# A change to a kernel

A Trainium2 kernel in raw Bass. Each change is traced through the code before it is run; then its result is given, and at the end why.

## The inputs

From the reference program:

~~~python
D_MODEL = 1024
BATCH = 1
SEQ = 1024
DEPTH = 1
EXPAND = 2
D_INNER = EXPAND * D_MODEL
D_CONV = D_INNER // 2
D_RET = D_INNER - D_CONV
RET_HEADS = 4
RET_QK_DIM = 256
RET_V_DIM = D_RET // RET_HEADS
CONV_WIDTH = 31
CHUNK = 128
ROPE_BASE = 10000.0
NORM_EPS = 1e-6
N_IN = 3 * D_CONV + 2 * RET_HEADS * RET_QK_DIM + 2 * D_RET
_first_inputs = first_inputs
_narrow_inputs = first_inputs
CHUNK_2 = 64
D_MIX = D_MODEL
HEAD_DIM = 64
GROUP_W = D_MIX // 4
A_GROUPS = GROUP_W // HEAD_DIM
A_BLOCK = 128
B_HEADS = GROUP_W // HEAD_DIM
B_PREV_CHUNKS = 8
B_BAND = (B_PREV_CHUNKS + 1) * CHUNK_2
REL_CLIP = 128
C_HEADS = GROUP_W // HEAD_DIM
IDX_HEADS = 8
IDX_DIM = 64
TOPK_MAX = 256
Q_BLOCK = 128
T5_BUCKETS = 32
T5_MAX_DIST = 128
N_MEM = 256
M_HEADS = GROUP_W // HEAD_DIM
DEEPNORM_ALPHA = (2 * DEPTH) ** 0.25
DEEPNORM_BETA = (8 * DEPTH) ** -0.25
LN_EPS = 1e-5
D_IN = sum(SPLITS)
_first_inputs_2 = second_inputs
_narrow_inputs_2 = second_inputs
CHUNK_3 = 64
D_FF = 2816
def setup_inputs(seed=0):
    out = dict(first_inputs(seed))
    for name, value in second_inputs(seed + 1).items():
        if name != "x":
            out[name + "_2"] = value
    for name, value in third_inputs(seed + 2).items():
        if name != "x":
            out[name + "_3"] = value
    return out
def setup_inputs(seed=0):
    import zlib
    import numpy as np
    out = dict(_drawn_inputs(seed))
    spreads = {}
    factors = {}
    for name, (base, spread) in spreads.items():
        noise = np.random.default_rng([zlib.crc32(name.encode()), seed]).standard_normal(out[name].shape)
        drawn = base * np.exp(spread * noise) if base else spread * noise
        out[name] = __import__('jax').numpy.asarray(drawn.astype(out[name].dtype))
    for name, factor in factors.items():
        out[name] = (out[name] * factor).astype(out[name].dtype)
    return out
~~~

## The kernel

This version passes the check below. Parts that the changes do not touch are left out, as marked.

~~~python
from contextlib import ExitStack
import numpy as np
import concourse.bass as bass
from concourse import mybir
F32 = mybir.dt.float32
F32R = mybir.dt.float32r
I32 = mybir.dt.int32
ACT = mybir.ActivationFunctionType
ALU = mybir.AluOpType
AXX = mybir.AxisListType.X
P = 128
S = 1024
# ... lines 13 to 26 left out
FT = D_FF // P
LEVELS = 7
POOL_WINDOWS = (2, 4, 8, 16)
# ... lines 30 to 32 left out
COL = {}
# ... lines 34 to 44 left out
        self.eng, self.sem, self.n = eng, sem, 0
# ... lines 46 to 56 left out
def build(nc, a, out):
    top = ExitStack()
    held = []
    def sem(name):
        held.append(nc.alloc_semaphore(name))
        return held[-1]
# ... lines 63 to 66 left out
    def at(kb, name, shape, dt=F32):
        size = 4 * int(np.prod(shape[1:]))
        assert kb * 1024 + size <= 206 * 1024, (name, kb, size)
        return nc.alloc_sbuf_tensor_at(name, shape, dt, offset=17 * 1024 + int(kb * 1024))
    with top:
# ... lines 72 to 100 left out
        ada_mod = [at(kb, f"ada_mod{j}", [P, KT, HALF]) for j, kb in enumerate((52, 68, 85, 101))]
        ada_sum = [at(kb, f"ada_sum{j}", [P, HALF]) for j, kb in enumerate((181, 183, 201, 203))]
# ... lines 103 to 143 left out
        def open_scalar(act):
# ... lines 145 to 164 left out
            for half, tiles in enumerate(((0, 2), (4, 6, 7))):
# ... lines 166 to 305 left out
        def multiply_split(pe, parts, rhs, n, split, done, free, base, evac_base, pairs=(0, 1)):
            with pe.Fori(0, n // len(pairs)) as i:
                for j, pr in enumerate(pairs):
# ... lines 309 to 327 left out
        v_mm, trig_in, rot_step = sem("v_mm"), sem("trig_in"), sem("rot_step")
# ... lines 329 to 331 left out
        csum, sqsum, inv = conv_acc, rot2, rot1
        sq = [qk_st[:, 2, :], qk_st[:, 3, :], sig[:]]
        csum_ok, mu_mm, cent_ok, sq_ok, sqsum_ok, sq_mm, std_ok, inv_ok, scaled_ok, act_ok = (sem("ln_" + x) for x in (
            "csum", "mu", "cent", "sq", "sqsum", "sqmm", "std", "inv", "scaled", "act"))
# ... lines 336 to 424 left out
        def first_tensor(pe):
            for n in range(2, N_JOBS):
                pe.wait_ge(job_lo, n + 1)
                if is_row(n):
                    m = n - V0
                    for t in range(TT):
# ... lines 431 to 436 left out
                        if m % KT == KT - 1:
                            last.then_inc(v_mm, 1)
                    if m % KT == KT - 1:
                        pe.wait_ge(v_mm, (m // KT + 1) * TT)
# ... lines 441 to 466 left out
        def first_scalar(act):
# ... lines 468 to 473 left out
            for n in range(N_JOBS):
# ... lines 475 to 495 left out
                elif n < G0:
                    m = n - V0
                    if m % KT == KT - 1:
                        for t in range(TT):
                            act.wait_ge(v_mm, m // KT * TT + t + 1)
# ... lines 501 to 519 left out
                if n == G0 + 9:
                    act.wait_ge(sq_mm, 1)
                    nc.scalar.activation(inv[:], flat(pair[3]), ACT.Sqrt, bias=eps6[:]).then_inc(std_ok, 1)
# ... lines 523 to 527 left out
        def first_vector(dve):
# ... lines 529 to 563 left out
            def deviation():
                dve.wait_ge(std_ok, 1)
                nc.vector.reciprocal(inv[:], inv[:]).then_inc(inv_ok, 1)
            def scale():
                dve.wait_ge(inv_ok, 1)
                for k in range(KT):
                    nc.vector.tensor_tensor(cT[:, k, :], cT[:, k, :], inv[:], ALU.mult).then_inc(scaled_ok, 1)
# ... lines 571 to 642 left out
        rs = at(205.375, "rs", [P, 4, HEADS])
# ... lines 644 to 741 left out
            def transposes(c):
                pe.wait_ge(on_ok, HEADS * (c + 1))
                if c + 1 < TT - 1:
                    pe.wait_ge(kd_ok, HEADS * (c + 2))
                else:
                    pe.wait_ge(ot_ok, KT * c)
                for j in range(KT):
                    last = nc.tensor.transpose(pair[0][:, j // 4, j % 4 * P:(j % 4 + 1) * P],
                                               onorm[:, j // 2, j % 2 * P:(j % 2 + 1) * P], ident[:])
                last.then_inc(ot_mm, 1)
# ... lines 752 to 781 left out
        def ret_scalar(act):
# ... lines 783 to 801 left out
            for c in range(TT):
# ... lines 803 to 805 left out
                nc.scalar.activation(rs[:, 1, :], rs[:, 0, :], ACT.Sqrt, bias=eps6[:]).then_inc(rstd_ok, 1)
# ... lines 807 to 819 left out
        def ret_vector(dve):
# ... lines 821 to 834 left out
            for c in range(TT):
# ... lines 836 to 843 left out
                chain.then(nc.vector.tensor_tensor(rs[:, 3, :], mv[:, :, 1], dec[:, 0:HEADS], ALU.mult))
                nc.vector.tensor_tensor(rs[:, 0, :], rs[:, 3, :], dec[:, 0:HEADS], ALU.mult).then_inc(var_ok, 1)
# ... lines 846 to 852 left out
                chain.then(nc.vector.reciprocal(rs[:, 2, :], rs[:, 1, :]))
                chain.then(nc.vector.tensor_tensor(rs[:, 2, :], rs[:, 2, :], dec[:, 0:HEADS], ALU.mult))
                if c:
                    dve.wait_ge(ot_mm, c)
                for h in range(HEADS):
                    o = pair[2][:, h // 2, h % 2 * RET_DK:(h % 2 + 1) * RET_DK]
                    nc.vector.tensor_scalar(onorm[:, h, :], o, mv[:, h, 0:1], rs[:, 2, h:h + 1], ALU.subtract,
# ... lines 860 to 885 left out
        def project_out(tag, lhs, w_tile, w_order, w_loads, res_src, xt, tmp, small, g_bc, b_bc, g_src, b_src, dst,
# ... lines 887 to 911 left out
            def run_sync(sp):
                for i, (to, src, _) in enumerate(w_loads):
# ... lines 914 to 927 left out
            def run_tensor(pe, tail=()):
                def transposes(t):
                    pe.wait_ge(h_ok, t + 1)
                    if t > raw_from:
                        pe.wait_ge(raw_ok, t - raw_from)
                    elif t:
                        pe.wait_ge(lo_ok if parts else tr_ok, t)
                    for k in range(KT):
                        last = nc.tensor.transpose(pair[2][:, k // 4, k % 4 * P:(k % 4 + 1) * P],
                                                   xt[:, t % ring, k * P:(k + 1) * P], ident[:])
                    last.then_inc(tr_mm, 1)
# ... lines 939 to 946 left out
                for n, k in enumerate(w_order):
# ... lines 948 to 960 left out
                for t in range(2, TT):
                    pe.wait_ge(res_ok, t - 1)
                    for h in range(2):
                        for n, k in enumerate(w_order):
# ... lines 965 to 1063 left out
        def first_parts(pool, early, own, raw_w, w_parts, raw_x, x_parts, x_ready):
            chain = Count(pool, own)
            ones = ones_col[:].broadcast_to([P, D])
            for i, (raw, (high, low)) in enumerate(zip(raw_w + [raw_x], w_parts + [x_parts])):
# ... lines 1068 to 1076 left out
        xo = [at(kb, f"xo{i}", [P, D]) for i, kb in enumerate((169, 173, 177))]
# ... lines 1078 to 1091 left out
        o1_mm, gate_ok, res_ok, sq_done, rms_ok, rr_ok, rms_x, bn_ok, bnv_ok, sd_ok, cent_ok2, rv_ok, h_ok, tr_mm, tr_ok = (
            sem("o1_" + x) for x in ("mm", "gate", "res", "sq", "rms", "rr", "rmsx", "bn", "var", "sd", "cent", "rv",
                                     "h", "tr", "trok"))
# ... lines 1095 to 1097 left out
        N_STEPS, NEW = len(O_GROUPS) * NK, NK - 2
# ... lines 1099 to 1165 left out
        def out_tensor(pe):
            def transposes(t):
                pe.wait_ge(h_ok, t + 1)
                if t and t < TT - 1:
                    pe.wait_ge(h2_lo_ok, t)
                for k in range(KT):
                    last = nc.tensor.transpose(tr_bank(t, k // 4)[:, k % 4 * P:(k % 4 + 1) * P],
                                               xo[t % 3][:, k * P:(k + 1) * P], ident[:])
                last.then_inc(tr_mm, 1)
            for n in range(N_STEPS):
# ... lines 1176 to 1183 left out
                for j, t in enumerate(O_GROUPS[g]):
# ... lines 1185 to 1220 left out
        def out_scalar(act):
# ... lines 1222 to 1248 left out
            for g, tokens in enumerate(O_GROUPS):
                at0 = NEW * (g + 1)
                highs(at0 + 2)
# ... lines 1252 to 1254 left out
                for j, t in enumerate(tokens):
# ... lines 1256 to 1260 left out
                    if j == 1:
                        highs(at0 + 3)
                act.wait_ge(sq_done, tokens[-1] + 1)
                nc.scalar.activation(sd1, ssq, ACT.Sqrt, bias=eps6[:], scale=1.0 / D).then_inc(rms_ok, 1)
                highs(at0 + 6)
# ... lines 1266 to 1269 left out
                for j, t in enumerate(tokens):
                    highs(at0 + 12 + j)
# ... lines 1272 to 1275 left out
        def out_vector(dve):
# ... lines 1277 to 1317 left out
            for g, tokens in enumerate(O_GROUPS):
                at0 = NEW * (g + 1)
                if g:
                    for j, t in enumerate(O_GROUPS[g - 1]):
                        out_lows(dve, NEW * g + 12 + j)
                        low_part(t)
                out_lows(dve, at0 + 2)
                add(0, tokens[0])
                out_lows(dve, at0 + 2)
                for j, t in enumerate(tokens[1:]):
                    add(j + 1, t)
                out_lows(dve, at0 + 3)
# ... lines 1330 to 1334 left out
                for j, t in enumerate(tokens):
                    normalize(j, t)
                    out_lows(dve, at0 + 4 + j)
                for j, t in enumerate(tokens):
                    center(j, t)
                    if j == 1:
                        out_lows(dve, at0 + 7)
# ... lines 1342 to 1344 left out
                for j, t in enumerate(tokens):
                    finish(j, t)
                    out_lows(dve, at0 + 8 + j)
# ... lines 1348 to 1355 left out
        reached = [at(kb, f"reached{t}", [P, (t + 1) * P], mybir.dt.uint8) for t, kb in ((6, 19.0625), (7, 14.5))]
# ... lines 1357 to 1381 left out
        ch_part_lo = [at(kb, f"ch_lo{i}", [P, KT, P], F32R) for i, kb in enumerate((5, 9, 201))]
        ch_part_hi = [at(kb, f"ch_hi{i}", [P, KT, P], F32R) for i, kb in enumerate((177, 104, 108, 176.5, 180.5))]
# ... lines 1384 to 1388 left out
        corner_set, counts_ok, step_ok, cand_ok, thr_ok, tie_step, reach_ok, sums_ok = (sem("top_" + x) for x in (
            "corner", "counts", "step", "cand", "thr", "tie", "reach", "sums"))
# ... lines 1391 to 1403 left out
        FILL_STEPS, WIDE = 2 * KT + KT * TT, next(n for n, (t, g) in enumerate(logits) if t == 4)
# ... lines 1405 to 1581 left out
        def mix_scalar(act):
# ... lines 1583 to 1595 left out
            def sums(first, end):
                for b in range(first, end):
                    for i, t in enumerate((7, 6)):
# ... lines 1599 to 1613 left out
            for n, (t, g) in enumerate(logits):
# ... lines 1615 to 1652 left out
        def mix_vector(dve):
# ... lines 1654 to 1692 left out
            def count(n, t, least, op):
                w, at0 = (t + 1) * P, (counts_upto(n) if n else 0) + t - 2
                if at0 >= 2:
                    dve.wait_ge(counts_ok, at0 - 1)
# ... lines 1697 to 1699 left out
            for n, o in enumerate(QB):
# ... lines 1701 to 1713 left out
            for n, (t, g) in enumerate(logits):
# ... lines 1715 to 1721 left out
                    dve.wait_ge(acc_ok, n)
                    nc.vector.scalar_tensor_tensor(sc, relu[:, n % 2, 0:w], iws[:, t, g:g + 1], sc, ALU.mult,
                                                   ALU.add).then_inc(acc_ok, 1)
                if n == ROW_LOW_AT:
                    row_low(1, 0)
                for t in range(TT):
                    if n == ROW_PIECE_AT[t]:
                        row_evacuation(1, t)
            dve.wait_ge(acc_ok, len(logits))
            for t in range(2, TT):
                last = nc.vector.memset(choice[0:64, SC_AT[t] + t * P + 64:SC_AT[t] + (t + 1) * P], 0.98 * LOWEST)
            last.then_inc(corner_set, 1)
            dve.wait_ge(corner_set, 1)
            found, room = top_f[:, 0, :], top_f[:, 1, :]
            thr, cand, step = top_i[:, 0, :], top_i[:, 1, :], top_i[:, 2, :]
            for t in range(2, TT):
                count(0, t, 0.0, ALU.is_ge)
            dve.wait_ge(counts_ok, 6)
            nc.vector.tensor_scalar(thr, found, TOPK - 0.5, 1.0, ALU.is_ge, ALU.subtract).then_inc(thr_ok, 1)
            dve.wait_ge(thr_ok, 1)
            nc.vector.tensor_scalar(cand, thr, 1 << 30, None, ALU.bitwise_xor).then_inc(cand_ok, 1)
            for n in range(31):
                bit = 30 - n
                dve.wait_ge(cand_ok, n + 1)
                for t in (7, 6):
                    nc.vector.tensor_scalar(reached[t - 6][:], scores(t), cand[:, t - 2:t - 1].bitcast(F32), None,
                                            ALU.is_ge).then_inc(reach_ok, 1)
                for t in range(2, 6):
                    count(n + 1, t, cand[:, t - 2:t - 1].bitcast(F32), ALU.is_ge)
                dve.wait_ge(counts_ok, counts_upto(n + 2))
                dve.wait_ge(sums_ok, 2 * (n + 1))
                nc.vector.tensor_scalar(step, found, TOPK - 0.5, float(1 << bit), ALU.is_ge, ALU.mult).then_inc(step_ok, 1)
                dve.wait_ge(step_ok, n + 1)
                dve.wait_ge(thr_ok, n + 1)
                if bit:
                    nc.vector.scalar_tensor_tensor(cand, thr, 1 << (bit - 1), step, ALU.bitwise_xor,
                                                   ALU.bitwise_xor).then_inc(cand_ok, 1)
                nc.vector.tensor_tensor(thr, thr, step, ALU.bitwise_xor).then_inc(thr_ok, 1)
                if n == 8:
                    gate_statistics()
                if n == 22:
                    gate_norm()
                if n in (27, 28):
                    gate_product(n - 27)
            dve.wait_ge(thr_ok, 32)
            for t in range(2, TT):
                count(32, t, thr[:, t - 2:t - 1].bitcast(F32), ALU.is_gt)
            dve.wait_ge(counts_ok, counts_upto(32) + 6)
            nc.vector.tensor_scalar(room, found, -1.0, float(TOPK), ALU.mult, ALU.add).then_inc(tie_step, 1)
            for n in range(TIES_AHEAD):
                tie_operation(dve, n)
        def tie_operation(dve, n):
            t, i = 2 + n // 6, n % 6
            sc, x = choice[:, SC_AT[t]:SC_AT[t] + (t + 1) * P], tie[:, 0:(t + 1) * P]
            least, room = top_i[:, 0, t - 2:t - 1].bitcast(F32), top_f[:, 1, t - 2:t - 1]
            dve.wait_ge(tie_step, n + 1)
            if i == 0:
                nc.vector.tensor_scalar(x, sc, least, None, ALU.is_equal).then_inc(tie_step, 1)
            elif i == 1:
                nc.vector.tensor_tensor_scan(out=x, data0=ones_col[:].broadcast_to([P, (t + 1) * P]), data1=x, initial=0.0,
                                             op0=ALU.mult, op1=ALU.add).then_inc(tie_step, 1)
            elif i == 2:
                nc.vector.tensor_scalar(x, x, room, None, ALU.is_le).then_inc(tie_step, 1)
            elif i == 3:
                nc.vector.scalar_tensor_tensor(x, sc, least, x, ALU.is_ge, ALU.mult).then_inc(tie_step, 1)
            elif i == 4:
                nc.vector.scalar_tensor_tensor(sc, sc, least, x, ALU.is_gt, ALU.max).then_inc(tie_step, 1)
            else:
                nc.vector.tensor_scalar(sc, sc, 1.0, -NEG, ALU.subtract, ALU.mult).then_inc(tie_step, 1)
        bias_b = [at(201, "bias_b0", [P, 2, BAND]), at(46, "bias_b1", [P, 2, BAND])]
        T5_NEAR = 4 * P
        t5 = at(84, "t5", [P, HEADS, T5_NEAR])
        t5_far = at(92, "t5_far", [P, HEADS])
        w_o2 = at(116, "w_o2", [P, KT, D])
        w_o2_ahead = [at(kb, f"w_o2_{k}", [P, D]) for k, kb in ((6, 180), (7, 201))]
        w_o2_hi = [at(kb, f"w_o2_hi{k}", [P, D], F32R) for k, kb in enumerate((36, 40, 24, 28, 32, 16, 20, 44))]
        w_o2_lo = at(116, "w_o2_lo", [P, KT, D], F32R)
        x2_first = [at(13 + i, f"x2_first{i}", [P, 2 * P], F32R)[:] for i in range(2)]
        def w_o2_tile(k):
            return w_o2_ahead[k - 6][:] if k >= 6 else w_o2[:, k, :]
# ... lines 1802 to 1808 stand in the diff
        def row_values(name):
            at0 = R2[name][0]
            return lambda kt, h: row2[:, kt, at0 + h * 64:at0 + (h + 1) * 64]
        s_x, pt_x = at(36, "s_x", [P, 4, BAND]), at(5, "pt_x", [P, 4, BAND])
        s_c, pt_c = at(100, "s_c", [P, 4, S]), at(20, "pt_c", [P, 4, S])
        group_m = {"q": chan("mq"), "gate": chan("mg"), "out": 6, "span": lambda t: (0, 2), "bias": None, "mask": None,
                   "keys": lambda h: kmT[64 * (h % 2):64 * (h % 2) + 64, h // 2, :],
                   "v": lambda kt, h: vm[:, kt, h * 64:(h + 1) * 64], "s": s_x, "pt": pt_x}
        group_b = {"q": chan("bq"), "gate": chan("bg"), "out": 2, "span": lambda t: (max(0, t - 4), min(t + 1, 5)),
                   "bias": lambda h, t, w: bias_b[h // 2][:, h % 2, BAND - w:BAND], "mask": lambda t: None,
                   "keys": chan_keys("bk"), "v": row_values("bv"), "s": s_x, "pt": pt_x}
        group_c = {"q": chan("cq"), "gate": chan("cg"), "out": 4, "span": lambda t: (0, t + 1),
                   "bias": lambda h, t, w: t5[:, h, T5_NEAR - min(w, 2 * P if t >= 4 else w):T5_NEAR],
                   "mask": lambda t: choice[:, SC_AT[t]:SC_AT[t] + (t + 1) * P] if t >= 2 else None,
                   "keys": chan_keys("ck"), "v": row_values("cv"), "s": s_c, "pt": pt_c}
        at_items = [(g, t, p) for g in (group_m, group_b, group_c) for t in range(TT) for p in range(2)]
        N_ITEMS, FIRST_B, FIRST_C = len(at_items), 2 * TT, 4 * TT
        def width(n):
            return at_items[n][0]["span"](at_items[n][1])[1] * P
        units = []
        last_unit = []
        for n in range(N_ITEMS):
            tiles = width(n) // P
            for hh in range(2):
                units += [(n, hh, k0, min(4, tiles - k0)) for k0 in range(0, tiles, 4)]
            last_unit.append(len(units))
        units_of = [[u for u in range(len(units)) if units[u][0] == n] for n in range(N_ITEMS)]
        t_bank = [pair[2][:, 0, :], pair[2][:, 1, :]]
        biased = [0]
        for n in range(N_ITEMS):
            biased.append(biased[-1] + (2 if at_items[n][0]["bias"] else 0))
# ... lines 1840 to 1847 stand in the diff
            return pair[3][:, m % 2, 0:P]
        def rep_slot(m):
            return pair[3][:, m % 2, P:2 * P]
        def score_banks(n):
            if width(n) > HALF:
                return (0, 1)
            return (n % 2,)
        def free_when(n):
            users = [m for m in range(n) if set(score_banks(m)) & set(score_banks(n))]
            return users[-1] if users else None
        def score_view(n, hh):
            b = score_banks(n)
            return flat(pair[hh])[:, b[0] * HALF:b[0] * HALF + width(n)]
        def attend_sync(sp):
            sp.wait_ge(ch_mm, N_CH)
            sp.dma_start(bias_b[1][:], a["bias_b"][:, 2:4, :]).then_inc(at_bias[1], 16)
            sp.dma_start(bias_b[0][:], a["bias_b"][:, 0:2, :]).then_inc(at_bias[0], 16)
            sp.wait_ge(a_mixed, 2)
            sp.dma_start(t5[:], a["bias_c"]).then_inc(at_c, 16)
            sp.dma_start(t5_far[:], bcast(a["bias_far"], 0, HEADS)).then_inc(at_c, 16)
            sp.wait_ge(mixed_ok, FIRST_C)
            for k in (0, 1, 6, 7):
                sp.dma_start(w_o2_tile(k), a["w_out2"][:, k, :]).then_inc(wo2_early, 16)
        def attend_tensor(pe):
            def scores(n):
                g, t, p = at_items[n]
                first, _ = g["span"](t)
                before = free_when(n)
                if before is not None:
                    if at_items[before][0]["bias"]:
                        pe.wait_ge(drained, biased[before + 1])
                    else:
                        pe.wait_ge(ex_ok, 2 * before + 2)
                for c0 in range(0, width(n), HALF):
                    w = min(HALF, width(n) - c0)
                    for hh in range(2):
                        r = 64 * hh
                        last = nc.tensor.matmul(pair[hh][:, score_banks(n)[c0 // HALF], 0:w],
                                                chT[g["q"] + p][r:r + 64, t * P:(t + 1) * P],
                                                g["keys"](2 * p + hh)[:, first * P + c0:first * P + c0 + w],
                                                start=True, stop=True)
                        if c0 + w == width(n):
                            last.then_inc(atsc_mm, 1)
            def transposes(n, hh):
                for u in units_of[n]:
                    _, h_, k0, count = units[u]
                    if h_ != hh:
                        continue
                    pe.wait_ge(ex_ok, 2 * n + hh + 1)
                    if u >= 2:
                        pe.wait_ge(pt_ok, u - 1)
                    for k in range(count):
                        last = nc.tensor.transpose(t_bank[u % 2][:, k * P:(k + 1) * P],
                                                   at_items[n][0]["s"][:, n % 2 * 2 + hh, (k0 + k) * P:(k0 + k + 1) * P],
                                                   ident[:])
                    last.then_inc(attr_mm, 1)
            def values(n):
                g, t, p = at_items[n]
                first, tiles = g["span"](t)
                pe.wait_ge(pt_ok, last_unit[n])
                if n >= 2:
                    pe.wait_ge(mixed_ok, n - 1)
                for k in range(tiles):
                    for hh in range(2):
# ... lines 1912 to 1931 stand in the diff
                g, t, p = at_items[n]
                s_ = g["s"][:, n % 2 * 2 + hh, 0:width(n)]
                act.wait_ge(sc_max, 2 * n + hh + 1)
                if g["bias"] is None and n >= 2:
                    act.wait_ge(attr_mm, last_unit[n - 2])
                nc.scalar.activation(s_, s_ if g["bias"] else score_view(n, hh), ACT.Exp,
                                     bias=nmax[:, n % 2 * 2 + hh:n % 2 * 2 + hh + 1],
                                     accum_out=sums[:, n % 4 * 2 + hh:n % 4 * 2 + hh + 1]).then_inc(ex_ok, 1)
            def copies(n, hh):
                for u in units_of[n]:
                    _, h_, k0, count = units[u]
                    if h_ != hh:
# ... lines 1944 to 1950 stand in the diff
                for hh in range(2):
                    if n >= 1:
                        copies(n - 1, hh)
                    if n < N_ITEMS:
                        exponent(n, hh)
        def attend_vector(dve):
            def maxima(n, hh):
                g, t, p = at_items[n]
                w, i = width(n), n % 2 * 2 + hh
                s_, p_, m_ = g["s"][:, i, 0:w], score_view(n, hh), mx[:, i:i + 1]
                dve.wait_ge(atsc_mm, 2 * n + hh + 1)
                if n >= 2:
                    dve.wait_ge(ex_ok, 2 * (n - 2) + hh + 1)
                if g["bias"] is None:
                    nc.vector.tensor_reduce(nmax[:, i:i + 1], p_, op=ALU.max, axis=AXX, negate=True).then_inc(sc_max, 1)
                else:
                    if n >= 2:
                        dve.wait_ge(attr_mm, last_unit[n - 2])
                    bias, mask = g["bias"](2 * p + hh, t, w), g["mask"](t)
                    if mask is None:
                        nc.vector.tensor_tensor_reduce(out=s_, in0=p_, in1=bias, scale=1.0, scalar=LOWEST,
                                                       op0=ALU.add, op1=ALU.max, accum_out=m_).then_inc(maxed, 1)
                        dve.wait_ge(maxed, biased[n] + hh + 1)
                        dve.sem_inc(drained, 1)
                    elif t >= 4:
                        far, near, f_ = slice(0, w - 2 * P), slice(w - 2 * P, w), mx_far[:, i:i + 1]
                        nc.vector.tensor_tensor(s_[:, near], p_[:, near], bias, ALU.add).then_inc(far_max, 1)
                        dve.wait_ge(tie_step, 1 + 6 * (t - 1))
                        nc.vector.tensor_tensor_reduce(out=s_[:, far], in0=p_[:, far], in1=mask[:, far], scale=1.0,
                                                       scalar=LOWEST, op0=ALU.add, op1=ALU.max,
                                                       accum_out=f_).then_inc(far_max, 1)
                        far_count[0] += 2
                        dve.wait_ge(far_max, far_count[0] - 1)
                        nc.vector.tensor_tensor_reduce(out=s_[:, near], in0=s_[:, near], in1=mask[:, near], scale=1.0,
                                                       scalar=LOWEST, op0=ALU.add, op1=ALU.max,
                                                       accum_out=m_).then_inc(maxed, 1)
                        dve.wait_ge(far_max, far_count[0])
                        dve.sem_inc(drained, 1)
                        dve.wait_ge(maxed, biased[n] + hh + 1)
                        nc.vector.tensor_scalar(nmax[:, i:i + 1], m_, f_, -1.0, ALU.max, ALU.mult).then_inc(sc_max, 1)
                        return
                    else:
                        nc.vector.tensor_tensor(s_, p_, bias, ALU.add).then_inc(drained, 1)
                        dve.wait_ge(drained, biased[n] + hh + 1)
                        dve.wait_ge(tie_step, 1 + 6 * (t - 1))
                        nc.vector.tensor_tensor_reduce(out=s_, in0=s_, in1=mask, scale=1.0, scalar=LOWEST,
                                                       op0=ALU.add, op1=ALU.max, accum_out=m_).then_inc(maxed, 1)
                    dve.wait_ge(maxed, biased[n] + hh + 1)
# ... lines 1999 to 2010 stand in the diff
                tok = slice(t * P, (t + 1) * P)
                dve.wait_ge(pv_mm, n + 1)
                nc.vector.tensor_tensor(gated_rep[:, n % 2, :], rep_slot(n), chT[g["gate"] + p][:, tok],
                                        ALU.mult).then_inc(rep_ok, 1)
                dve.wait_ge(rep_ok, n + 1)
                nc.vector.tensor_tensor(mixedT[:, g["out"] + p, tok], o_slot(n), gated_rep[:, n % 2, :],
                                        ALU.mult).then_inc(mixed_ok, 1)
            for n in range(N_ITEMS + 3):
                if n == FIRST_B:
                    for i, b in enumerate(bias_b):
                        dve.wait_ge(at_bias[i], 16)
                        nc.vector.memset(b[0:64, :, BAND - 64:BAND], NEG)
                        nc.vector.memset(b[64:128, :, 0:64], NEG).then_inc(corner_ok, 1)
                    dve.wait_ge(corner_ok, 2)
                if n == FIRST_C:
                    dve.wait_ge(at_c, 32)
                    nc.vector.tensor_tensor(t5[:], t5[:], t5_far[:].rearrange("p (h o) -> p h o", o=1).broadcast_to(
                        [P, HEADS, T5_NEAR]), ALU.subtract).then_inc(corner_ok, 1)
                    dve.wait_ge(corner_ok, 3)
                    nc.vector.memset(t5[0:64, :, T5_NEAR - 64:T5_NEAR], NEG).then_inc(corner_ok, 1)
                    dve.wait_ge(corner_ok, 4)
                if n < N_ITEMS:
                    maxima(n, 0)
                if 0 <= n - 1 < N_ITEMS:
                    reciprocals(n - 1)
                if n < N_ITEMS:
                    maxima(n, 1)
                if n >= 3:
                    mix(n - 3)
                if TIES_AHEAD + n < N_TIES:
                    tie_operation(dve, TIES_AHEAD + n)
        with nc.Block() as block:
            @block.sync
            def _(sp):
                first_sync(sp)
                ret_sync(sp)
                out_sync(sp)
                mix_sync(sp)
                attend_sync(sp)
            @block.tensor
            def _(pe):
                first_tensor(pe)
                ret_tensor(pe)
                out_tensor(pe)
                mix_tensor(pe)
                attend_tensor(pe)
            @block.scalar
            def _(act):
                first_scalar(act)
                ret_scalar(act)
                out_scalar(act)
                mix_scalar(act)
                attend_scalar(act)
            @block.vector
            def _(dve):
                first_vector(dve)
                ret_vector(dve)
                out_vector(dve)
                mix_vector(dve)
                attend_vector(dve)
            @block.gpsimd
            def _(pool):
                ret_gpsimd(pool)
                mix_gpsimd(pool)
        clear_semaphores()
        h3T = (at(84, "h3_hi", [P, KT, S], F32R), at(174, "h3_lo", [P, KT, S], F32R))
        p3_w = [sem(f"p3_w{s}") for s in range(3)]
        P3_ORDER = [0, 1, 2, 3, 4, 8, 5, 9, 6, 10, 7, 11, 12, 13, 14, 15]
        N_WIN = sum(4 + w.bit_length() - 1 for w in POOL_WINDOWS)
        def w3_tile(n):
            return a["w_ch3"][P3_ORDER[n], :, :]
        def first_of_third(sp):
            for n in range(2):
                sp.dma_start(wt[:, n, :, :], w3_tile(n).rearrange("p (k c) -> p k c", k=KT)).then_inc(p3_w[n], 16)
        h3 = nc.dram_tensor("h3", (S, D), F32, kind="Internal").ap()
        ALPHA = float(2.0 ** 0.25)
        mixed_lo = at(52, "mixed_lo", [P, KT, S], F32R)
        second_out = project_out("out2", lambda k, t: mixedT[:, k, t * P:(t + 1) * P], w_o2_tile,
                    [0, 1, 6, 7, 2, 3, 4, 5],
                    [(w_o2[:, k:k + 2, :], a["w_out2"][:, k:k + 2, :], n) for n, k in ((4, 2), (6, 4))], h2,
# ... lines 2091 to 2104 left out
        p3_lo = [at(kb, f"p3_lo{i}", [P, KT, P], F32R)[:] for i, kb in enumerate((5, 9, 116))]
        p3_hi_at = [at(kb, f"p3_hi{i}", [P, KT, P], F32R)[:] for i, kb in enumerate((120, 124, 48, 148))]
# ... lines 2107 to 2168 left out
        with nc.Block() as block:
# ... lines 2170 to 2285 left out
                def transposes(c):
                    pe.wait_ge(on3_ok, c + 1)
                    if c:
                        pe.wait_ge(y3_ok, c)
                    for h in range(HEADS):
                        last = nc.tensor.transpose(pair[2][:, 0, h * P:(h + 1) * P], on3[:, h, :], ident[:])
                    last.then_inc(ot3_mm, 1)
# ... lines 2293 to 2325 left out
            def _(act):
# ... lines 2327 to 2357 left out
                for w in range(N_T3):
# ... lines 2359 to 2361 left out
                    for i, n in enumerate(todo):
# ... lines 2363 to 2377 left out
                for i, t in enumerate(I_ORDER):
# ... lines 2379 to 2396 left out
            def _(dve):
# ... lines 2398 to 2413 left out
                for g, w in enumerate(POOL_WINDOWS):
# ... lines 2415 to 2507 left out
                for i, t in enumerate(I_ORDER):
# ... lines 2509 to 2556 left out
        up_parts = [[at(kb, f"up_{name}{n}", [P, KT, P], F32R)[:] for name, kb in zip(("hi", "lo"), places)]
                    for n, places in enumerate(((156, 80), (201, 9), (184, 172), (176, 180)))]
# ... lines 2559 to 2566 left out
        t_parts = {name: [at(kb, f"{name}_{part}", [P, 4, HALF], F32R)[:] for part, kb in zip(("hi", "lo"), places)]
                   for name, places in (("t3", (88, 96)), ("t2", (104, 112)), ("t1", (80, 136)), ("t4", (128, 120)))}
        tile3_raw = at(144, "tile3_raw", [P, KT, P])
        t_sums = {name: at(kb, f"{name}_raw", [P, 4, HALF])[:]
                  for name, kb in (("t3", 96), ("t2", 112), ("t1", 136), ("t4", 120))}
# ... lines 2572 to 2600 left out
        def tile_cols(tile, tap):
            at0 = COL["conv_w_3"][0] + tap * 2 * FT + tile
            return cols[:, at0:at0 + 1]
        def bias_col(tile):
            at0 = COL["conv_b_3"][0] + tile
            return cols[:, at0:at0 + 1]
# ... lines 2607 to 2610 left out
        def two(kb, name, dt=F32):
            return at(kb, name, [P, 2, HALF], dt)[:]
        def apart(kb, name, dt=F32):
            return at(kb, name, [P, 2, D], dt)[:, :, 0:HALF]
        def one(kb, name, dt=F32):
            return at(kb, name, [P, 1, HALF], dt)[:]
# ... lines 2617 to 2619 left out
        wb = [two(kb, f"wb{c}") for c, kb in enumerate((80, 84, 164, 168))] + [apart(50, "wb4"), one(14, "wb5")]
        xc = [apart(kb, f"xc{c}") for c, kb in enumerate((34, 42, 66, 74, 18))] + [one(26, "xc5")]
# ... lines 2622 to 2624 left out
        slots = [[two(88 + 16 * s + 4 * i, f"dn_{part}{s}", F32R) for i, part in enumerate(("x_hi", "x_lo", "w_hi", "w_lo"))]
                 for s in range(2)]
        last_slots = [[apart(kb, f"dn_last2_{i}", F32R) for i, kb in enumerate((34, 42, 66, 74))],
                      [two(120 + 4 * i, f"dn_last3_{i}", F32R) for i in range(4)],
                      [two(142 + 4 * i, f"dn_last4_{i}", F32R) for i in range(4)],
                      [one(kb, f"dn_last5_{i}", F32R) for i, kb in enumerate((136, 138, 158, 160))]]
# ... lines 2631 to 3371 left out
def shape_constants():
# ... lines 3373 to 3387 left out
    inv = np.stack([1.0 / np.minimum(np.arange(1, 17), w) for w in POOL_WINDOWS]).astype(f)
    return {
        "ident": np.eye(P, dtype=f), "cosT": np.cos(theta).astype(f), "sinT": np.sin(theta).astype(f),
        "ret_mask": mask.astype(f), "qk_dec": np.concatenate([qdec, kdec], 1).astype(f),
        "levels": lev, "pool_inv": np.ascontiguousarray(np.broadcast_to(inv[None], (P, 4, 16))),
# ... lines 3393 to 3455 left out
~~~

## The check

Each version is built for the chip and then run in the instruction-level simulator with its race detector on. The run must end, and the outputs must be finite and agree with the reference within bounds. A version can fail by a data race, a semaphore race, a deadlock, NaN or inf, wrong values, a read of memory that it has not written, or a refusal by the build. The simulator fills memory that was never written with NaN and refuses most reads of bytes that still belong to an earlier tile.

## Change 1, to the kernel above

~~~diff
--- before.py
+++ after.py
@@ -1802,7 +1802,7 @@
         small_x = at(177, "small_x", [P, 32])
         nmax, sums, mx, rsum = small_x[:, 0:4], small_x[:, 4:12], small_x[:, 12:16], small_x[:, 16:24]
         mx_far = small_x[:, 24:28]
-        sums_rep = at(178, "sums_rep", [P, 2, 2, 64])
+        sums_rep = [at(kb, f"sums_rep{i}", [P, 2, 64]) for i, kb in enumerate((178, 178.5, 51, 51.5))]
         gated_rep = at(179, "gated_rep", [P, 2, P])
         def chan_keys(name):
             return lambda h: chT[chan(name, h // 2)][64 * (h % 2):64 * (h % 2) + 64, :]
@@ -1840,8 +1840,8 @@
         at_bias = [sem(f"at_bias{i}") for i in range(2)]
         at_c, atsc_mm, drained, maxed, sc_max, ex_ok = (sem("at_" + x) for x in (
             "t5", "sc", "drained", "maxed", "max", "exp"))
-        attr_mm, pt_ok, pv_mm, inv_sums, rs_ok, rep_ok, mixed_ok, corner_ok, far_max = (sem("at_" + x) for x in (
-            "tr", "pt", "pv", "inv", "rs", "rep", "mixed", "corner", "far_max"))
+        attr_mm, pt_ok, v_mm, pv_mm, inv_sums, rs_ok, rep_ok, mixed_ok, corner_ok, far_max = (sem("at_" + x) for x in (
+            "tr", "pt", "v", "pv", "inv", "rs", "rep", "mixed", "corner", "far_max"))
         far_count = [0]
         wo2_early, wo2_own = sem("wo2_early"), sem("wo2_own")
         def o_slot(m):
@@ -1912,20 +1912,27 @@
                         last = nc.tensor.matmul(o_slot(n)[64 * hh:64 * hh + 64, :], g["v"](first + k, 2 * p + hh),
                                                 g["pt"][:, n % 2 * 2 + hh, k * P:(k + 1) * P],
                                                 start=(k == 0), stop=(k == tiles - 1))
+                last.then_inc(v_mm, 1)
+            def repeated(n):
                 pe.wait_ge(rs_ok, n + 1)
-                nc.tensor.transpose(rep_slot(n), sums_rep[:, n % 2, :, :].rearrange("p h d -> p (h d)"),
+                nc.tensor.transpose(rep_slot(n), sums_rep[n % 4][:].rearrange("p h d -> p (h d)"),
                                     ident[:]).then_inc(pv_mm, 1)
             pe.wait_ge(ch_out, N_CH - 2)
-            for n in range(N_ITEMS + 2):
+            for n in range(N_ITEMS + 3):
+                narrow = 0 <= n - 1 < N_ITEMS and len(units_of[n - 1]) == 2
                 if n < N_ITEMS:
                     scores(n)
                 if n == 0:
                     pe.wait_ge(ch_out, N_CH)
                 if 0 <= n - 1 < N_ITEMS:
                     transposes(n - 1, 0)
-                if n >= 2:
+                if narrow:
+                    transposes(n - 1, 1)
+                if n >= 3:
+                    repeated(n - 3)
+                if 0 <= n - 2 < N_ITEMS:
                     values(n - 2)
-                if 0 <= n - 1 < N_ITEMS:
+                if 0 <= n - 1 < N_ITEMS and not narrow:
                     transposes(n - 1, 1)
         def attend_scalar(act):
             def exponent(n, hh):
@@ -1944,7 +1951,7 @@
                         continue
                     act.wait_ge(attr_mm, u + 1)
                     if n >= 2:
-                        act.wait_ge(pv_mm, n - 1)
+                        act.wait_ge(v_mm, n - 1)
                     nc.scalar.activation(at_items[n][0]["pt"][:, n % 2 * 2 + hh, k0 * P:(k0 + count) * P],
                                          t_bank[u % 2][:, 0:count * P], ACT.Copy).then_inc(pt_ok, 1)
             for n in range(N_ITEMS + 1):
@@ -1999,12 +2006,12 @@
                     nc.vector.tensor_scalar(nmax[:, i:i + 1], m_, -1.0, None, ALU.mult).then_inc(sc_max, 1)
             def reciprocals(n):
                 dve.wait_ge(ex_ok, 2 * n + 2)
-                if n >= 2:
-                    dve.wait_ge(pv_mm, n - 1)
+                if n >= 4:
+                    dve.wait_ge(pv_mm, n - 3)
                 at0 = n % 4 * 2
                 nc.vector.reciprocal(rsum[:, at0:at0 + 2], sums[:, at0:at0 + 2]).then_inc(inv_sums, 1)
                 dve.wait_ge(inv_sums, n + 1)
-                nc.vector.tensor_copy(sums_rep[:, n % 2, :, :], rsum[:, at0:at0 + 2].rearrange(
+                nc.vector.tensor_copy(sums_rep[n % 4][:], rsum[:, at0:at0 + 2].rearrange(
                     "p (h o) -> p h o", o=1).broadcast_to([P, 2, 64])).then_inc(rs_ok, 1)
             def mix(n):
                 g, t, p = at_items[n]
~~~

### Trace

1. Hunks in order.
 - `sums_rep` goes from one [P,2,2,64] tile at 178 to four [P,2,64] tiles at 178, 178.5, 51 and 51.5.
 - A semaphore `sem("at_v")` is bound to `v_mm`.
 - `values(n)` now ends with `last.then_inc(v_mm, 1)`. The ones-style transpose moves into `repeated(n)`, which keeps `rs_ok`, `pv_mm` and `rep_slot`.
 - The PE loop runs to N_ITEMS+3, issues `repeated(n-3)` before `values(n-2)`, and moves `transposes(n-1,1)` earlier when the item has two units.
 - ACT `copies` waits on `v_mm` instead of `pv_mm`.
 - DVE `reciprocals` waits `pv_mm >= n-3` for n>=4, and writes `sums_rep[n % 4]`.

2. Bytes. Each new tile is 2*64*4 = 512 B, so the four cover 178..179 and 51..52. `gated_rep` starts at 179, and `small_x` (128 B) sits at 177. On the low side, `bias_b1` is at 46 with 2*576*4 = 4608 B and ends at 50.5. `s_x` is 36..45 and `mixed_lo` starts at 52. `w_o2_hi` at 44 ends at 48. `p3_hi` at 48 reaches 52, but its name belongs to the work of the next Block. None of the printed attend tiles overlaps 51..52. The owner of those bytes during the mixing phase, if any, is in omitted lines.

3. First write of the new bytes: `reciprocals(2)` waits `ex_ok >= 6`, which follows `scores(2)` on PE, itself after all of `mix_tensor`, and ACT's and DVE's own mix work. Each `repeated(m)` reads `sums_rep[m % 4]` only after `rs_ok >= m+1`, so no unwritten byte is read.

4. The name `v_mm`. An earlier line reads `v_mm, trig_in, rot_step = sem("v_mm"), ...` in the same `build` scope, and `first_tensor` and `first_scalar` are closures over it. They are called inside `with nc.Block()`, after the new assignment. So the first phase now also uses the `at_v` semaphore, and the old one sits idle. Does that break the first phase? PE increments and both waiters (`pe.wait_ge(v_mm, (m // KT + 1) * TT)`, `act.wait_ge(v_mm, m // KT * TT + t + 1)`) see the same object, starting from zero. Their counts are unchanged.

5. In the attend phase the count does not start from zero. Each group with m % KT == KT-1 adds TT = 8; with G groups the base is 8G, at least 8. `copies(n)` waits `v_mm >= n-1`: for n=2 it wants 1, already met. For n=20 it wants 19, which names `values` of an item 8G places too early. The wait therefore no longer protects `pt`.

6. What else orders `copies(n)` after `values(n-2)`, which reads pt slot n%2? Before each copy stands `act.wait_ge(attr_mm, u + 1)`, with u a unit of item n. That increment comes from `transposes(n, hh)` in PE iteration n+1. `values(n-2)` is issued in PE iteration n. The Trainium skill's TensorE page states that matmuls start and complete in program order, so the transpose increment follows completion of those value matmuls. n=2: `values(0)` in iteration 2, `transposes(2,0)` in iteration 3. n=20: 20 against 21. n=47: 47 against 48. The stale wait is redundant, and the `pt` overwrite stays ordered by `attr_mm`.

7. Does the shared count form a semaphore race? All printed increments come from PE matmuls in order, so each waited value names one fixed increment. There is no clear between the phases: `clear_semaphores()` follows the Block. No second engine adds to it in the printed lines.

8. PSUM slots. `repeated(m)` writes bank m%2 of `pair[3]`, in iteration m+3. The previous reader of that bank is `mix(m-2)`. `values(m)`, earlier on PE, waited `mixed_ok >= m-1`, which covers it. Later `values(m+2)` waits `mixed_ok >= m+1`, so `mix(m)` is done. In iteration m+3 `values(m+1)` writes the other bank after `mixed_ok >= m`. `mix(m)` reads bank m%2 only after `pv_mm >= m+1`, the transpose that follows `values(m)` on PE. The transpose clears written bits only after the value group of that bank has closed, and `o_slot` data stays.

9. SBUF reuse. `reciprocals(4)` waits `pv_mm >= 1`, hence `repeated(0)` has read slot 0. `reciprocals(47)` waits 44, hence items 0..43; slot 3 was last used by 43. `sums` column n%4 is rewritten by `exponent(n)` after `sc_max` of n, which DVE issues after `reciprocals(n-4)`, whose result was waited on through `inv_sums`. `rsum` of n-4 was read by a copy whose `rs_ok` increment `repeated(n-4)` awaited before `pv_mm`.

10. Deadlock, iteration 5. PE: `scores(5)` needs item 3's exponentials; `transposes(4,0)` and, narrow, `transposes(4,1)` need `ex_ok` of item 4 and copies of item 3, all from ACT iterations 3 and 4. `repeated(2)` needs `rs_ok >= 3`, from DVE iteration 3. `values(3)` needs `mixed_ok >= 2`, so `mix(1)` in DVE iteration 4, which needs `pv_mm >= 2` from `repeated(1)` in PE iteration 4. The chain only looks backwards.

11. Wide items (four units): `transposes(n-1,1)` stays after `values(n-2)`. Its unit needs `copies(n-1,0)`, which ACT issues first in iteration n and whose only live waits are on `transposes(n-1,0)`. `scores(n)` on two banks waits for `maxima(n-1,1)`, and this sits before `mix(n-4)` in DVE iteration n-1. For narrow items, the second unit waits `pt_ok >= u-1`, a copy of item n-2, issued by ACT in iteration n-1. No cycle.

12. Ends. n=3 runs `repeated(0)` after `values(0)` from n=2. n=N_ITEMS+1 runs `values(47)`, and n=N_ITEMS+2 runs only `repeated(47)`. DVE's `mix(47)` in iteration 50 finds `pv_mm` = 48.

13. Operands: the transpose input is still [P,128] fp32, unit step. One semaphore more is allocated; the total cannot be formed from printed lines.

14. Weighing: the name collision is a real slip, yet it only empties a wait that `attr_mm` plus PE order already covers, and the first phase stays consistent. The riskiest new access is the `sums_rep` write at 51..52, next to `bias_b1` ending at 50.5; after it, the `pt` overwrite, closed by `act.wait_ge(attr_mm, u + 1)`. The forecast is a pass, with residual risk from unseen owners of 51..52 and from hidden users of `v_mm`.

Verdict before the run: it passes the check (chance of passing: 77 in 100).

### Result

The version passed the check. It also gave the right result on a Trainium2 chip.

## Why change 1 passed

A near version failed with a data race:

~~~text
RaceCondition: Single-core race (core 0)
WRITE(w_o2_6_691) without proper synchronization with prior op READ(sums_rep_705) which is PE instruction #6585, but this WRITE is only synchronized with PE instructions through #6576. The current op is SDMA packets on HWDGE queue of SP (qSPDynamicHW) engines 0,1,2,3,4,5,6,7,8,9,10,11,12,13,14,15 (#219 on engine 0).
Prior Instruction I-8303 :  PE Matmult wait:S[at_rs]>=33 out=[dt.float32@pair3_set+128:[[1024, 128], [1, 128]]] in=[dt.float32@ident_50_set:[[128, 128], [1, 128]], dt.float32@sums_rep_705_set:[[512, 128], [1, 128]]] start_tensor_calc=True stop_tensor_calc=True is_transpose=True tile_size=(128, 128) tile_position=(0, 0)  update:S[at_pv]++1
[cut]
~~~

From that version to this one:

~~~diff
--- before.py
+++ after.py
@@ -1803,5 +1803,5 @@
         nmax, sums, mx, rsum = small_x[:, 0:4], small_x[:, 4:12], small_x[:, 12:16], small_x[:, 16:24]
         mx_far = small_x[:, 24:28]
-        sums_rep = at(181, "sums_rep", [P, 4, 2, 64])
+        sums_rep = [at(kb, f"sums_rep{i}", [P, 2, 64]) for i, kb in enumerate((178, 178.5, 51, 51.5))]
         gated_rep = at(179, "gated_rep", [P, 2, P])
         def chan_keys(name):
@@ -1916,5 +1916,5 @@
             def repeated(n):
                 pe.wait_ge(rs_ok, n + 1)
-                nc.tensor.transpose(rep_slot(n), sums_rep[:, n % 4, :, :].rearrange("p h d -> p (h d)"),
+                nc.tensor.transpose(rep_slot(n), sums_rep[n % 4][:].rearrange("p h d -> p (h d)"),
                                     ident[:]).then_inc(pv_mm, 1)
             pe.wait_ge(ch_out, N_CH - 2)
@@ -2012,5 +2012,5 @@
                 nc.vector.reciprocal(rsum[:, at0:at0 + 2], sums[:, at0:at0 + 2]).then_inc(inv_sums, 1)
                 dve.wait_ge(inv_sums, n + 1)
-                nc.vector.tensor_copy(sums_rep[:, n % 4, :, :], rsum[:, at0:at0 + 2].rearrange(
+                nc.vector.tensor_copy(sums_rep[n % 4][:], rsum[:, at0:at0 + 2].rearrange(
                     "p (h o) -> p h o", o=1).broadcast_to([P, 2, 64])).then_inc(rs_ok, 1)
             def mix(n):
~~~

The easiest place to break was the home of `sums_rep`, because SP loads weights while attention still runs. After `sp.wait_ge(mixed_ok, FIRST_C)`, with `FIRST_C` = 32, SP starts `w_o2_tile(k)` for k in 0, 1, 6, 7. `mixed_ok` at 32 proves `mix(31)`, which needs `pv_mm` at 32, so it covers `repeated(31)` and nothing later. Items 32 to 47 still read `sums_rep`.

The near version placed it at 181, four slots of 512 B, 181..183. `w_o2_ahead` puts `w_o2_6` at 180, 4096 B, 180..184. The message shows that pair: the SP write of `w_o2_6_691` against a PE transpose reading `sums_rep_705` under `S[at_rs]>=33`, which is `repeated(32)`.

Here `enumerate((178, 178.5, 51, 51.5))` keeps the slots in 178..179 and 51..52. The four loads land in 116..124, 180..184 and 201..205, so none touches them. The deciding rule comes from the code's waits and offsets, and the message confirms it.

Reuse within the four slots is closed by `dve.wait_ge(pv_mm, n - 3)`. The reused name `v_mm` empties the wait in `copies`, but `act.wait_ge(attr_mm, u + 1)` still orders the `pt` overwrite through PE program order.

The trace in hindsight. The forecast was right. Step 6 decided the hardest ordering question: `values(n-2)` in PE iteration n precedes the transposes of item n in iteration n+1. Steps 8 to 12 recount correctly, 48 items and the last wait of 44 included. Step 2 has two false figures, and step 14 repeats one. It takes `BAND` as 576, but `group_b` spans up to five tiles, so `s_x` and `BAND - w` need at least 640. At 640, `s_x` fills 36..46 and `bias_b1` fills 46..51, ending exactly where the new slots begin. The conclusion that they do not overlap still holds.

The trace has a gap: step 2 compares 51..52 with neighbours but never sets 178..179 against the SP loads at 180 and 201, the hazard of the near version. Steps 2 and 14 left owners of 51..52, and hidden users of `v_mm`, to omitted lines; step 13 left the semaphore total open. The passing build and race check settle these for the simulator, and the correct chip result agrees. Step 5's base 8G rests on an unprinted G.

To carry over. When a buffer grows or its reads move later, compare its bytes with every prefetch DMA issued during that phase, and work out from the DMA's wait value which reads it really covers. When a name bound to a semaphore is rebound, check which earlier closures now share its count and what else orders the weakened waits.
